# A change to a kernel

A Trainium2 kernel in raw Bass. Each change is traced through the code before it is run; then its result is given, and at the end why.

## The inputs

From the reference program:

~~~python
D_MODEL = 1024
BATCH = 1
SEQ = 256
DEPTH = 4
DEC_BATCH = 1
DEC_SEQ = 64
PAST_LEN = 128
CHUNK = 64
N_MIXERS = 3
N_A = (DEPTH + 2) // 3
N_B = (DEPTH + 1) // 3
N_C = DEPTH // 3
NORM_EPS = 1e-6
ROPE_THETA = 500000.0
Q_BLOCK = 128
A_HEADS = 16
A_HEAD_DIM = 64
A_KV_HEADS = 2
A_ROT = A_HEAD_DIM // 4
IDX_HEADS = 8
IDX_DIM = 64
IDX_ROT = IDX_DIM // 4
TOPK_MAX = 256
A_O_Q = A_HEADS * A_HEAD_DIM
A_O_K = A_O_Q + A_KV_HEADS * A_HEAD_DIM
A_O_V = A_O_K + A_KV_HEADS * A_HEAD_DIM
A_O_QI = A_O_V + IDX_HEADS * IDX_DIM
A_O_KI = A_O_QI + IDX_DIM
A_IN = A_O_KI + IDX_HEADS
B_HEAD_DIM = 64
B_HEADS = D_MODEL // B_HEAD_DIM
B_DECAY_LORA = 64
B_ICL_LORA = 64
B_GATE_LORA = 128
B_GN_EPS = 64e-5
C_HEADS = 16
C_NOPE = 64
C_ROPE = 32
C_V = 64
C_Q_RANK = 512
C_KV_RANK = 256
C_IN = C_Q_RANK + C_KV_RANK + C_ROPE
D_FF = 2816
CONV_W = 3
kernel_name = 'hybrid_dsa_rwkv7_mla_convffn_step'
F32 = jnp.float32
~~~

The reference program's inputs, by name, type and shape:

~~~text
x_prompt: float32 [1, 256, 1024]
x_sample: float32 [1, 64, 1024]
cache_a_k: float32 [2, 1, 128, 2, 64]
cache_a_v: float32 [2, 1, 128, 2, 64]
cache_a_idx: float32 [2, 1, 128, 64]
state_b_wkv: float32 [1, 1, 16, 64, 64]
state_b_shift: float32 [1, 1, 1024]
cache_c_latent: float32 [1, 1, 128, 256]
cache_c_rope: float32 [1, 1, 128, 32]
state_ffn_conv: float32 [4, 1, 2, 5632]
n_mix: float32 [4, 1024]
n_ffn: float32 [4, 1024]
n_final: float32 [1024]
a_w_in: float32 [2, 1024, 1864]
a_w_out: float32 [2, 1024, 1024]
b_mu: float32 [1, 6, 1024]
b_w_rkv: float32 [1, 3, 1024, 1024]
b_w0: float32 [1, 1024]
b_w1: float32 [1, 1024, 64]
b_w2: float32 [1, 64, 1024]
b_a0: float32 [1, 1024]
b_a1: float32 [1, 1024, 64]
b_a2: float32 [1, 64, 1024]
b_g1: float32 [1, 1024, 128]
b_g2: float32 [1, 128, 1024]
b_k_k: float32 [1, 1024]
b_k_a: float32 [1, 1024]
b_r_k: float32 [1, 16, 64]
b_ln_w: float32 [1, 1024]
b_ln_b: float32 [1, 1024]
b_w_out: float32 [1, 1024, 1024]
c_w_in: float32 [1, 1024, 800]
c_g_q: float32 [1, 512]
c_g_kv: float32 [1, 256]
c_w_uq: float32 [1, 512, 1536]
c_w_ukv: float32 [1, 256, 2048]
c_w_out: float32 [1, 1024, 1024]
f_w_up: float32 [4, 1024, 5632]
f_w_conv: float32 [4, 3, 5632]
f_b_conv: float32 [4, 5632]
f_w_down: float32 [4, 2816, 1024]
~~~

## The kernel

This version passes the check below. Parts that the changes do not touch are left out, as marked.

~~~python
from contextlib import ExitStack
import numpy as np
import concourse.bass as bass
from concourse import mybir
F32 = mybir.dt.float32
F32R = mybir.dt.float32r
ALU = mybir.AluOpType
ACT = mybir.ActivationFunctionType
D, KD = 1024, 8
SEQ, DEC, PAST = 256, 64, 128
T = DEC + SEQ
KEYS = PAST + T
DEPTH, DFF = 4, 2816
NF = DFF // 128
TG = T + 2
# ... lines 16 to 19 left out
REPLACED, INVALID, OFF = -3.3e38, -2.0e38, -1e30
# ... lines 21 to 25 left out
VOFF, _n = {}, 0
for _name, _rows in VECS:
    VOFF[_name] = _n
    _n += _rows
NVEC = _n
VGROUPS = -(-NVEC // 128)
# ... lines 32 to 40 left out
def constants():
# ... lines 42 to 56 left out
    def tables(rot):
        half = rot // 2
# ... lines 59 to 61 left out
    def rotate(rot, base, n, m):
        p = np.zeros((n, m), np.float32)
        half = rot // 2
# ... lines 65 to 114 left out
        self.layer = None
# ... lines 116 to 120 left out
def build(nc, i_, o_):
# ... lines 122 to 131 left out
    for layer in range(DEPTH):
# ... lines 133 to 169 left out
        for m, half in DOWN_ORDER:
# ... lines 171 to 180 left out
    with ExitStack() as ctx:
        base = [-(-nc.sbuf_base // 64) * 64]
        def at(name, shape, dt, offset):
            return nc.alloc_sbuf_tensor_at(name, shape, dt, offset=offset)
        def size(shape):
            b = 4
            for x in shape[1:]:
                b *= x
            return -(-b // 64) * 64
        def sb(name, shape, dt=F32):
            t = at(name, shape, dt, base[0])
            base[0] += size(shape)
            return t
        def sem(name):
            return ctx.enter_context(nc.semaphore(name))
        xT = sb("xT", [128, KD, T])
        con = sb("con", [128, NCONST])
        V = sb("V", [128, VGROUPS * 128])
        raw_at = base[0]
        raw = [sb(f"raw{j}", [128, SLOT]) for j in range(2)]
        hi = [sb(f"hi{j}", [128, SLOT], F32R) for j in range(2)]
        lo = [sb(f"lo{j}", [128, SLOT], F32R) for j in range(2)]
# ... lines 203 to 208 stand in the diff
        rms_at = base[0]
        rms = sb("rms", [128, T])
        rstd = sb("rstd", [128, T])
        xn = sb("xn", [128, 2, T])
# ... lines 213 to 215 left out
        def region(start):
            pos = [start]
            def take(name, shape, dt=F32):
                t = at(name, shape, dt, pos[0])
                pos[0] += size(shape)
# ... lines 221 to 230 left out
        xin = take("xin", [128, 3, D])
# ... lines 232 to 238 left out
        ust = take("ust", [128, 2, 2, 2 * NF])
# ... lines 240 to 247 left out
        PT = take("PT", [128, 1024])
# ... lines 249 to 267 left out
        SC = take("SC", [128, 576])
        SW = take("SW", [128, 576])
# ... lines 270 to 292 left out
        LATH, LATL = (take(nm, [128, 2, KEYS], F32R) for nm in ("LATH", "LATL"))
        take = region(over)
        HN = take("HN", [128, KD, T])
        XX = take("XX", [128, KD, T])
        AR = take("AR", [128, 2, KD, T])
        LW, R = AR[:, 0, :, :], AR[:, 1, :, :]
        MX = LW
        K = take("K", [128, KD, T])
        A = take("A", [128, KD, T])
        VV = take("VV", [128, KD, T])
        over_s = over + 7 * size([128, KD, T])
        take = region(over_s + size([128, KD, T]))
        G = take("G", [128, KD, T])
# ... lines 306 to 324 left out
        JJ = [at(f"JJ{par}", [128, 2, PAIRS, 2 * CHUNK], F32, spots[par][0]) for par in range(2)]
        KBt = [at(f"KBt{par}", [128, 2, PAIRS, CHUNK], F32, spots[par][1]) for par in range(2)]
        UV = [at(f"UV{par}", [128, 2, PAIRS, CHUNK], F32, spots[par][1] + 2 * PART_B) for par in range(2)]
        KB = at("KB", [128, PAIRS, 2 * CHUNK], F32, x_at + PART_B)
        SSi = chunk_parts("SSi", sq_at)
        RH, X1, DT, Z0, Z1 = (chunk_parts(nm, over + PART_B * z) for z, nm in enumerate(("RH", "X1", "DT", "Z0", "Z1")))
        HT = chunk_parts("HT", x_at)
# ... lines 332 to 339 left out
        psum = [ctx.enter_context(nc.psum_tensor(f"bank{b}", [128, 512], F32)) for b in range(8)]
        w_raw = [sem("w_raw0"), sem("w_raw1")]
        (w_hi, w_lo, mm_done, con_in, vec_in, x_in, cache_in, stored) = map(
            sem, "w_hi w_lo mm_done con_in vec_in x_in cache_in stored".split())
        (vt_ready, v_copied, xt_ready, x_done, sq_done, ssq_done, ms_done, rms_done, xn_done) = map(
            sem, "vt_ready v_copied xt_ready x_done sq_done ssq_done ms_done rms_done xn_done".split())
        (u_evac, c2_done, hist_done, ust_done, ffn_step, silu_done, g_done, ust_turned, ust_copied) = map(
            sem, "u_evac c2_done hist_done ust_done ffn_step silu_done g_done ust_turned ust_copied".split())
        (tile_evac, perm_done, cos_done, rope_done, turned, turned_in, rows_out, dots_done, relu_done, score_done,
         mask_done, mask_copied) = map(sem, ("tile_evac perm_done cos_done rope_done turned turned_in rows_out dots_done "
                                             "relu_done score_done mask_done mask_copied").split())
        (qk_done, max_done, exp_done, prob_done, pt_turned, pt_act, pt_dve, pv_done, oh_done, ol_done) = map(
            sem, "qk_done max_done exp_done prob_done pt_turned pt_act pt_dve pv_done oh_done ol_done".split())
        rows_turned = sem("rows_turned")
        (swap_done, dve_c, act_c, pool_c, pads_set, y_turned, y_copied, xh_done, rstd_done, u_raw, cosr_done, rows_scaled) = map(
            sem, "swap_done dve_c act_c pool_c pads_set y_turned y_copied xh_done rstd_done u_raw cosr_done rows_scaled".split())
        NORMS = [("in", 8)]
        for layer in range(DEPTH):
# ... lines 358 to 360 left out
        norm_base = np.cumsum([0] + [n for _, n in NORMS]).tolist()
        norm_of, k_ = {}, 1
        for layer in range(DEPTH):
# ... lines 364 to 369 left out
        norm_final = k_ - 1
        x_norms = [j for j, (_, n) in enumerate(NORMS) if n == 8]
        xs_of = {j: s for s, j in enumerate(x_norms)}
        class Chain:
            def __init__(self, eng, s):
                self.eng, self.s, self.n = eng, s, 0
            def __call__(self, ins):
                ins.then_inc(self.s, 1)
                self.n += 1
                self.eng.wait_ge(self.s, self.n)
        def gain(j, k):
            name, layer = j
            return vcol(name, layer * 8 + k if name != "n_final" else k)
        GAIN = {}
        for layer in range(DEPTH):
            GAIN[norm_of[layer, "mix"]] = ("n_mix", layer)
            GAIN[norm_of[layer, "ffn"]] = ("n_ffn", layer)
        GAIN[norm_final] = ("n_final", 0)
        TILES = ((0, 64), (64, 128), (192, 128))
        (mix_done, rkv_evac, lora_in, lora_mid, lora_act, lora_out, lora_evac, shift_set, shift_turned, shift_out) = map(
            sem, "mix_done rkv_evac lora_in lora_mid lora_act lora_out lora_evac shift_set shift_turned shift_out".split())
        (mx_done, lora_mix, mix_raw, mix_hi, cc_done, decay_done, kk_sq, hs_done, hs_root, hs_inv, fanned, kk_used, gain_done, keys_done, bonus_in, bonus_out) = map(
            sem, "mx_done lora_mix mix_raw mix_hi cc_done decay_done kk_sq hs_done hs_root hs_inv fanned kk_used gain_done keys_done bonus_in bonus_out".split())
# ... lines 393 to 398 stand in the diff
        PREP = ("J0", "J1", "J2", "J3", "T0", "T1", "vt0", "vt1")
        PE_ORDER = [(nm, 0) for nm in ("s0", "mT", "m") + PREP]
        for c in range(CHUNKS + 1):
# ... lines 402 to 445 left out
        def _(sp):
            sp.dma_start(con[:, :], i_["const"]).then_inc(con_in, 16)
            xs, xp = i_["x_sample"][0], i_["x_prompt"][0]
            sp.dma_start(xin[0:64, 0, :], xs).then_inc(x_in, 16)
            sp.dma_start(xin[:, 1, :], xp[0:128]).then_inc(x_in, 16)
            sp.dma_start(xin[:, 2, :], xp[128:256]).then_inc(x_in, 16)
# ... lines 452 to 456 left out
            def wait_free(n):
                if not isinstance(n, int) or n >= 2:
                    sp.wait_ge(w_hi, n - 1)
                    sp.wait_ge(w_lo, n - 1)
            n = 0
            while n < N:
                s = slabs[n]
                if s.kind == "up":
                    layer = s.layer
                    w = i_["f_w_up"][layer]
                    with sp.Fori(0, NF // 2) as i:
                        for j in range(2):
                            wait_free(i * 2 + (n + j))
                            dst = raw[(n + j) % 2][:, 0:2048].rearrange("p (k w) -> p k w", w=256)
                            for h in range(2):
                                src = w[:, bass.ds((i * 2 + j) * 128 + h * DFF, 128)].rearrange("(k p) n -> p k n", p=128)
                                sp.dma_start(dst[:, :, h * 128:h * 128 + 128], src).then_inc(w_raw[(n + j) % 2], 16)
                    n += NF
                else:
                    wait_free(n)
                    if s.kind == "out" and s.layer == 1 and s.idx == 0:
                        sp.wait_ge(rec_pe, PE_AT["q", CHUNKS - 1])
                        taken(sp, "p8", CHUNKS - 1)
                    if s.kind == "out" and s.layer == 1 and s.idx == 1:
# ... lines 481 to 486 stand in the diff
        for layer in range(DEPTH):
            R0[layer], E0[layer], Q0[layer], ROWS_BEFORE[layer] = r_, e_, q_, w_
            mixer = layer % 3
# ... lines 490 to 494 left out
        XN = {j: 8 * z for z, j in enumerate(j for j in x_norms if j != norm_of[1, "mix"])}
        def norm_next(layer):
            return norm_of[layer + 1, "mix"] if layer + 1 < DEPTH else norm_final
        LATE = {j for j in XN if j != norm_final}
        @block.gpsimd
        def _(pool):
            chain = Chain(pool, pool_c)
            stores = [0]
            def store(dst, src):
                pool.dma_start(dst, src).then_inc(stored, 16)
                stores[0] += 1
# ... lines 506 to 517 left out
            def squares(j, n_tiles=8):
                for k in range(n_tiles):
                    c = norm_base[j] + k + 1
                    pool.wait_ge(sq_done, c)
                    if k == 0:
                        if j:
                            pool.wait_ge(ms_done, j)
                        pool.tensor_copy(ssq[:, :], sq[:, (c - 1) % 2, :]).then_inc(ssq_done, 1)
                    else:
                        pool.wait_ge(ssq_done, c - 1)
                        pool.tensor_tensor(ssq[:, :], ssq[:, :], sq[:, (c - 1) % 2, :], ALU.add).then_inc(ssq_done, 1)
            squares(0)
            def split_lo(n, first, end):
# ... lines 531 to 533 left out
                for part in range(first, end):
                    c_ = slice(w_ * part, w_ * part + w_)
                    ins = pool.tensor_tensor(lo[n % 2][:, c_], raw[n % 2][:, c_], hi[n % 2][:, c_].bitcast(F32), ALU.subtract)
                if end == 4:
                    ins.then_inc(w_lo, 1)
            def rope(q, t_count, cos, sin, dst, rows=128):
# ... lines 540 to 542 left out
                c_, s_ = qcos[0:rows, q % 2, :], qsin[0:rows, q % 2, :]
                pool.tensor_tensor(c_, qraw[0:rows, q % 2, :], cos, ALU.mult).then_inc(cos_done, 1)
# ... lines 545 to 547 left out
                pool.tensor_tensor(dst, c_, s_, ALU.add).then_inc(rope_done, 1)
            def ffn(layer):
# ... lines 550 to 553 left out
                for j in range(2):
                    ins = pool.memset(upad[:, j, :, 66:68], 0.0)
                ins.then_inc(pads_set, 1)
                pool.wait_ge(rstd_done, norm_of[layer, "ffn"] + 1)
                def step(f, j, first):
                    if not first:
                        pool.wait_ge(ffn_step, (f + (F0 - 2)) * 6 + 4)
                    pool.tensor_copy(upad[:, j, :, 0:2], st[:, :, :, bass.ds(f, 1)].rearrange("p r h f -> p h (r f)")
                                     ).then_inc(hist_done, 1)
                    pool.wait_ge(u_raw, f + (F0 + 1))
                    for c, n_ in ((0, 64), (64, SEQ)):
                        cols_ = slice(c + 2 + 2 * (c > 0), c + 2 + 2 * (c > 0) + n_)
                        ins = pool.tensor_tensor(upad[:, j, :, cols_], upad[:, j, :, cols_],
                                                 rstd[:, c:c + n_].rearrange("p (o n) -> p o n", o=1).to_broadcast([128, 2, n_]), ALU.mult)
                    ins.then_inc(u_evac, 1)
                    pool.wait_ge(u_evac, f + (F0 + 1))
                    for seg, c in ((0, 64), (1, TG)):
                        ins = pool.tensor_copy(
                            ust[:, seg, :, :].rearrange("p r (h f) -> p h r f", h=2)[:, :, :, bass.ds(f, 1)].rearrange("p h r f -> p h (r f)"),
                            upad[:, j, :, c:c + 2])
                    ins.then_inc(ust_done, 1)
                for j in range(2):
                    step(j, j, True)
# ... lines 577 to 583 stand in the diff
                for dst, src in ((L1[:, :, 0:64], i_["b_w1"][0].rearrange("(k p) n -> p k n", p=128)),
                                 (L1[:, :, 64:128], i_["b_a1"][0].rearrange("(k p) n -> p k n", p=128)),
                                 (L1[:, :, 128:256], i_["b_g1"][0].rearrange("(k p) n -> p k n", p=128)),
                                 (L2[0:64, 0, :], i_["b_w2"][0]), (L2[64:128, 0, :], i_["b_a2"][0]), (L2[:, 1, :], i_["b_g2"][0])):
                    pool.dma_start(dst, src).then_inc(lora_in, 16)
                pool.wait_ge(shift_out, 1)
                for z, name in enumerate(("b_shift_sample", "b_shift_prompt")):
                    store(o_[name][0, 0].rearrange("(k q) -> k q", q=128), shot[8 * z:8 * z + 8, :])
                state = i_["state_b_wkv"][0, 0].rearrange("(q e) i j -> e i q j", e=2)
                for m in range(KD):
# ... lines 594 to 596 left out
                    chain(pool.tensor_tensor(K[:, m, :], K[:, m, :], sq[:, m % 2, :], ALU.mult))
# ... lines 598 to 658 left out
            for layer in range(DEPTH):
                mixer, inst = layer % 3, layer // 3
                if mixer == 0:
                    if inst:
                        pool.wait_ge(x_done, 8 * xs_of[norm_of[layer, "mix"]] + 8)
# ... lines 664 to 670 left out
                    pool.tensor_tensor(sinr[:, :], C("sin_a"), rstd[:, :], ALU.mult).then_inc(cosr_done, 1)
# ... lines 672 to 676 left out
                    for z, (c, n_) in enumerate(TILES):
# ... lines 678 to 684 left out
                        store(dst[2], KIo[0:n_, z, :])
# ... lines 686 to 694 left out
                    squares(norm_of[layer, "ffn"])
                elif mixer == 1:
                    pool_rwkv(layer)
                    squares(norm_of[layer, "ffn"])
                else:
                    pool_mla(layer)
                    squares(norm_of[layer, "ffn"])
                ffn(layer)
                pool.wait_ge(ust_copied, layer + 1)
# ... lines 704 to 712 stand in the diff
        def _(pe):
            ident, ones = C("ident"), C("ones")
            def ready(n):
# ... lines 716 to 719 left out
            def product(out, n, c0, xh, xl, m=128, start=True, stop=True, before=None):
                wh, wl = parts(n)
                kt = slabs[n].kt
                for k in range(kt):
# ... lines 724 to 728 left out
                    last = pe.matmul(out, b, xh(k), start=False, stop=(stop and k == kt - 1))
                last.then_inc(mm_done, 1)
            def x_ready(j):
                return lambda k: pe.wait_ge(xn_done, XN[j] + k + 1)
            def turn(out, in_):
                n_ = in_.shape[0]
                return pe.transpose(out, in_, ident[0:n_, 0:n_])
            def mean_square(j):
                pe.wait_ge(ssq_done, norm_base[j + 1])
                pe.matmul(psum[7][:, 0:T], ones, ssq[:, :], start=True, stop=True).then_inc(ms_done, 1)
            pe.wait_ge(con_in, 16)
            pe.wait_ge(vec_in, 16 * vec_loads[0])
            for g in range(VGROUPS):
# ... lines 742 to 744 left out
                turn(psum[2 + g % 2][:, 0:n_], vrows[0:n_, g, :]).then_inc(vt_ready, 1)
            pe.wait_ge(x_in, 48)
            for k in range(KD):
                if k >= 2:
                    pe.wait_ge(x_done, k - 1)
                for z, (c, n_) in enumerate(TILES):
                    last = turn(psum[k % 2][:, c:c + n_], xin[0:n_, z, k * 128:(k + 1) * 128])
                last.then_inc(xt_ready, 1)
            def qk(q, qt, kt_of, kdim):
# ... lines 754 to 759 left out
                for e in range(2):
                    last = pe.matmul(psum[5][64 * e:64 * e + 64, 0:192], qt(e)[:, 0:64], kt_of(e)[:, 0:192], start=True, stop=True)
                last.then_inc(qk_done, 1)
            def turn_probs(q):
# ... lines 764 to 774 left out
                turn(psum[7][0:64, 384:512], L[:, 896:960]).then_inc(pt_turned, 1)
            def values(q, vals):
# ... lines 777 to 790 left out
                for e in range(2):
                    vs = vals(e)[1]
                    last = pe.matmul(outs[e][:, 0:64], vs, PT[0:64, 896 + 64 * e:960 + 64 * e], start=False, stop=True,
                                     skip_group_check=True)
                last.then_inc(pv_done, 1)
            def mixer_out(layer, xh, xl, wait):
# ... lines 797 to 799 left out
                for m in range(KD):
# ... lines 801 to 803 left out
                    if m >= 2:
                        pe.wait_ge(x_done, xb + m - 1)
                    product(psum[4 + m % 2][:, 0:T], n, 128 * (m % 2), xh, xl)
            def ffn(layer):
                F0 = NF * layer
                u0, d0 = first_slab[layer, "up"], first_slab[layer, "down"]
                jn = norm_of[layer, "ffn"]
                def up(f, n, j, first, before=None):
                    pe.wait_ge(w_lo, f + (u0 + 1))
                    if not first:
                        pe.wait_ge(u_raw, f + (F0 - 1))
                    for h in range(2):
                        product(psum[2 * j + h][:, 0:T], n, 128 * h, lambda k: XH[:, k, :], lambda k: XL[:, k, :],
                                before=before if h == 0 else None)
                        if before and h == 0:
                            mean_square(jn)
                for j in range(2):
                    up(j, u0 + j, j, True, x_ready(jn) if j == 0 else None)
                with pe.Fori(1, NF // 2) as i:
                    for j in range(2):
                        up(i * 2 + j, u0 + j, j, False)
                xb = 8 * xs_of[norm_next(layer)]
                def down_half(n_ready, n, j, half, before=None):
# ... lines 827 to 837 stand in the diff
                pe.wait_ge(g_done, F0 + 21)
# ... lines 839 to 851 stand in the diff
                E, Rb, Q = E0[layer], R0[layer], Q0[layer]
                slab_of = [0, 0, 0, 1, 1, 2, 2, 3, 3] + [4 + j // 2 for j in range(8)]
                col_of = [0, 128, 136, 0, 128, 0, 128, 0, 128] + [128 * (j % 2) for j in range(8)]
                def project(t):
# ... lines 856 to 859 left out
                    product(psum[q_bank(t)][:, 0:T], n, col_of[t], lambda k: XH[:, k, :],
                            lambda k: XL[:, k, :], before=x_ready(jn) if t == 0 else None)
                    if t == 0:
                        mean_square(jn)
# ... lines 864 to 866 left out
                for g in range(2):
                    turn(psum[3][:, 128 * g:128 * g + 128], ck[:, g, :, :].rearrange("p u d -> p (u d)"))
                turn(psum[3][:, 256:384], ci[:, :, :].rearrange("p u d -> p (u d)")).then_inc(turned, 1)
                pe.wait_ge(rope_done, Rb + 3)
                pe.wait_ge(rows_scaled, inst + 1)
                for z, (c, n_) in enumerate(TILES):
# ... lines 873 to 877 left out
                    turn(b[0:n_, 320:448], WIf[:, c:c + n_]).then_inc(rows_turned, 1)
# ... lines 879 to 913 left out
            def pe_rwkv(layer):
# ... lines 915 to 918 left out
                for a in range(3):
                    r_ = (slice(0, 64), slice(64, 128), slice(0, 128))[a]
                    c_ = (slice(0, 64), slice(64, 128), slice(128, 256))[a]
                    for k in range(KD):
                        pe.wait_ge(lora_mix, KD * a + k + 1)
                        last = pe.matmul(psum[4 + a][r_, 0:T], L1[:, k, c_], (LW, A, K)[a][:, k, :], start=(k == 0), stop=(k == KD - 1))
# ... lines 925 to 980 left out
                def heads(name, c, lhs, rhs, opens=True, closes=True):
                    out = bank_free(name, c) if opens else bank_of(name, c)
                    for q in range(PAIRS):
                        for r_ in HALF:
                            last = pe.matmul(out[r_, col(q)], lhs[r_, q, :], rhs[r_, q, :], start=opens and (closes or q == 0),
                                             stop=closes, skip_group_check=True)
                    last.then_inc(rec_pe if closes else rec_begun, 1)
                def turn_heads(name, c, src):
                    out = bank_free(name, c)
                    for q in range(PAIRS):
                        for r_ in HALF:
                            last = pe.matmul(out[r_, col(q)], src[r_, q, :], ident[r_, r_], start=True, stop=True, skip_group_check=True)
# ... lines 993 to 998 left out
                def joint(c):
                    pe.wait_ge(kb_done, c + 1)
                    for g in range(2):
                        out = [bank_free(f"J{2 * g + e}", c) for e in range(2)]
                        for q in range(4 * g, 4 * g + 4):
                            for e, r_ in enumerate(HALF):
                                last = pe.matmul(out[e][:, 128 * (q % 4):128 * (q % 4) + 128].rearrange("p (a n) -> p a n", a=2),
# ... lines 1006 to 1009 left out
                def turns(c):
                    out = [bank_free(f"T{e}", c) for e in range(2)]
                    for q in range(PAIRS):
                        for e, r_ in enumerate(HALF):
                            last = pe.transpose(out[e][:, col(q)], KB[r_, q, :], ident[r_, r_])
# ... lines 1015 to 1017 left out
                    for q in range(PAIRS):
                        for e, r_ in enumerate(HALF):
                            last = pe.transpose(out[e][0:64, col(q)], VV[r_, q, 64 * c:64 * c + 64], ident[r_, r_])
                            if q == PAIRS - 1:
                                last.then_inc(rec_pe, 1)
                def right_values(c):
# ... lines 1024 to 1026 left out
                    for q in range(PAIRS):
                        for e, r_ in enumerate(HALF):
                            last = pe.matmul(out[r_, col(q)], JJ[par][0:64, e, q, 0:64], UV[par][0:64, e, q, :],
# ... lines 1030 to 1050 left out
                def state_and_rows(c):
# ... lines 1052 to 1056 left out
                    for q in range(PAIRS):
                        for e, r_ in enumerate(HALF):
                            last = pe.matmul(out[r_, col(q)], KBt[par][:, e, q, :], UV[par][:, e, q, :], start=True, stop=True,
                                             skip_group_check=True)
# ... lines 1061 to 1066 left out
                    for q in range(PAIRS):
                        for e, r_ in enumerate(HALF):
                            last = pe.matmul(out[r_, col(q)], JJ[par][:, e, q, 64:128], UV[par][:, e, q, :], start=(c == 1), stop=True,
                                             skip_group_check=True)
# ... lines 1071 to 1074 left out
                def rows_turn(c):
                    pe.wait_ge(y_normed, c + 1)
                    turn_heads("yt", c, YN)
# ... lines 1078 to 1143 left out
            def pe_mla(layer):
                s0, jn = first_slab[layer, "mix"], norm_of[layer, "mix"]
                E, Rb, Q = E0[layer], R0[layer], Q0[layer]
                def rows_turn():
                    pe.wait_ge(latf_done, 2)
                    pe.wait_ge(rope_done, Rb + 1)
                    pe.wait_ge(rms_done, norm_of[layer, "ckv"] + 1)
                    pe.wait_ge(mla_cached, 1)
                    for z, (c, n_) in enumerate(TILES):
                        b = psum[(7, 6, 4)[z]]
                        for k in range(2):
                            turn(b[0:n_, 128 * k:128 * k + 128], LATF[:, k, PAST + c:PAST + c + n_])
                        turn(b[0:n_, 256:352], KPE[:, c:c + n_]).then_inc(rows_turned, 1)
# ... lines 1157 to 1177 left out
                for j in range(2):
# ... lines 1179 to 1181 left out
                    for st, c in enumerate((0, 128, 192, 320)):
# ... lines 1183 to 1185 left out
                        for k in range(2):
# ... lines 1187 to 1189 left out
                            last = pe.matmul(b[:, 0:512], LATL[:, k, c:c + 128], vh, start=False, stop=(k == 1))
                        last.then_inc(mm_done, 1)
# ... lines 1192 to 1222 left out
                for p in range(PAIRS):
# ... lines 1224 to 1226 left out
                    def vals(e):
                        c = slice(64 * (2 * p + e), 64 * (2 * p + e) + 64)
# ... lines 1229 to 1231 left out
                        project(2 * p + 8)
                        project(2 * p + 9)
                mixer_out(layer, lambda k: OH[:, k, :], lambda k: OL[:, k, :], lambda: pe.wait_ge(ol_done, Q + PAIRS))
# ... lines 1235 to 1247 stand in the diff
            def split_hi(n, n_expr=None, raw_count=None):
                s_ = slabs[n]
                act.wait_ge(w_raw[n % 2], raw_after[n] if raw_count is None else raw_count)
# ... lines 1251 to 1256 left out
                act.activation(hi[n % 2][:, 0:w_], raw[n % 2][:, 0:w_], ACT.Copy).then_inc(w_hi, 1)
            def squares(j, src, count):
                for k in range(NORMS[j][1]):
                    square(j, k, src(k), count(k))
            def square(j, k, src, wait):
                wait()
                c = norm_base[j] + k + 1
                if c > 2:
                    act.wait_ge(ssq_done, c - 2)
                act.activation(sq[:, (c - 1) % 2, :], src, ACT.Square).then_inc(sq_done, 1)
            def root(j):
                act.wait_ge(ms_done, j + 1)
                n_ = 128.0 * NORMS[j][1]
                act.activation(rms[:, :], psum[7][:, 0:T], ACT.Sqrt, bias=eps_col, scale=1.0 / n_).then_inc(rms_done, 1)
            eps_col = C("eps")[:, 0:1]
            act.wait_ge(con_in, 16)
            for g in range(VGROUPS):
                n_ = min(128, NVEC - 128 * g)
                act.wait_ge(vt_ready, g + 1)
                act.copy(V[:, 128 * g:128 * g + n_], psum[2 + g % 2][:, 0:n_]).then_inc(v_copied, 1)
            for k in range(KD):
                square(0, k, xT[:, k, :], lambda: act.wait_ge(x_done, k + 1))
            split_hi(0)
            def exps(q):
                act.wait_ge(max_done, q + 1)
                for u, (a, b) in enumerate(UNITS):
                    ins = act.activation(LS(q)[:, a:b], LS(q)[:, a:b], ACT.Exp, scale=-1.0,
                                         bias=negmax[:, slot(q), u:u + 1], accum_out=sums[:, slot(q), u:u + 1])
                ins.then_inc(exp_done, 1)
            def pt_copy(q):
# ... lines 1287 to 1290 left out
                act.copy(PT[0:64, 896:1024], psum[7][0:64, 384:512]).then_inc(pt_act, 1)
            def out_hi(q, p):
                act.wait_ge(pv_done, q + 1)
                act.copy(OH[:, p, :], psum[2][:, 0:T]).then_inc(oh_done, 1)
            def mixer_out(layer):
                s0, j = first_slab[layer, "out"], norm_of[layer, "ffn"]
                xb = 8 * xs_of[j]
                for m in range(KD):
                    if m % 2 == 0:
                        split_hi(s0 + m // 2 + 1)
                    square(j, m, xT[:, m, :], lambda: act.wait_ge(x_done, xb + m + 1))
            def ffn(layer):
                F0 = NF * layer
                u0, d0 = first_slab[layer, "up"], first_slab[layer, "down"]
                jn = norm_next(layer)
# ... lines 1306 to 1312 left out
                def step(f, j, n_later, raw_count, mm_free, first, tile0):
# ... lines 1314 to 1317 left out
                    for h in range(2):
                        act.copy(upad[:, j, h, 2:66], ps[h][:, 0:64])
                        ins = act.copy(upad[:, j, h, 68:TG + 2], ps[h][:, 64:T])
                    ins.then_inc(u_raw, 1)
# ... lines 1322 to 1326 left out
                    w_ = VOFF["f_w_conv"] + (layer * 3 + 2) * 44
                    b_ = VOFF["f_b_conv"] + layer * 44
                    for h in range(2):
                        ins = act.activation(conv[:, j, h, :], upad[:, j, h, 2:TG + 2], ACT.Identity,
                                             scale=V[:, bass.ds(f + (w_ + NF * h), 1)], bias=V[:, bass.ds(f + (b_ + NF * h), 1)])
                    ins.then_inc(c2_done, 1)
# ... lines 1333 to 1335 left out
                with act.Fori(1, NF // 2 - 1) as i:
# ... lines 1337 to 1339 left out
                for j in range(2):
                    n = u0 + NF - 2 + j
                    step(NF - 2 + j, j, n + 2, raw_after[n + 2], done_after[n], False, False)
                split_hi(d0 + 2)
# ... lines 1344 to 1349 stand in the diff
                        if n > d0 + 3 and n < N:
                            split_hi(n, mm2 and mm2(half), raw2 and raw2(half))
                    c = m + norm_base[jn]
# ... lines 1353 to 1358 stand in the diff
                if layer:
# ... lines 1360 to 1365 stand in the diff
                             lambda half: (i - 1) * 32 + raw_after[d0 + 2 * (2 + j) + half + 1],
# ... lines 1367 to 1373 stand in the diff
                E, Rb, Q = E0[layer], R0[layer], Q0[layer]
                firsts = {0: 0, 3: 1, 5: 2, 7: 3, 11: 5, 13: 6}
                done = done_after[s0 - 1] if s0 else 0
                def evac(t):
# ... lines 1378 to 1384 left out
                    elif t == 4:
# ... lines 1386 to 1392 left out
                    act.copy(dst, psum[q_bank(t)][:, 0:T]).then_inc(tile_evac, 1)
                for t in range(9):
                    evac(t)
                for z, (c, n_) in enumerate(TILES):
# ... lines 1397 to 1401 left out
                    act.copy(WI[0:n_, z, :], b[0:n_, 440:448]).then_inc(rows_out, 1)
# ... lines 1403 to 1593 left out
            def act_mla(layer):
# ... lines 1595 to 1601 left out
                for t in range(7):
# ... lines 1603 to 1610 left out
                    if t == 3:
                        act.wait_ge(perm_done, 1)
                        act.copy(qraw[0:96, Rb % 2, :], psum[3][0:96, 0:T]).then_inc(placed, 1)
                        root(nkv)
                def rows_copy():
                    for z, (c, n_) in enumerate(TILES):
                        act.wait_ge(rows_turned, ROWS_BEFORE[layer] + z + 1)
                        b = psum[(7, 6, 4)[z]]
                        act.copy(lato[0:n_, z, :], b[0:n_, 0:256])
                        act.copy(ropeo[0:n_, z, :], b[0:n_, 256:352]).then_inc(rows_out, 1)
                    act.wait_ge(rstd_done, nkv + 1)
                    root(nq)
# ... lines 1623 to 1655 left out
                        if p in (0, 2):
                            split_hi(s0 + 8 + p // 2)
                        head(2 * p + 9)
                mixer_out(layer)
# ... lines 1660 to 1670 stand in the diff
            def split_lo(n, count=None):
                s_ = slabs[n]
                dve.wait_ge(w_hi, n + 1 if count is None else count)
# ... lines 1674 to 1676 left out
            def scale_of(j):
                dve.wait_ge(rms_done, j + 1)
                dve.reciprocal(rstd[:, :], rms[:, :]).then_inc(rstd_done, 1)
                dve.wait_ge(rstd_done, j + 1)
            def x_parts(j, k, c=None):
                c = k if c is None else c
                x, xh, xl = (t_[:, bass.ds(c, 1), :].rearrange("p o n -> p (o n)") for t_ in (xT, XH, XL))
                name, l_ = GAIN[j]
                g_ = V[:, bass.ds(c + (VOFF[name] + 8 * l_), 1)]
                dve.wait_ge(x_done, c + (8 * xs_of[j] + 1))
                dve.tensor_scalar(xh, x, g_, None, ALU.mult).then_inc(xh_done, 1)
                dve.wait_ge(xh_done, c + (XN[j] + 1))
                dve.scalar_tensor_tensor(out=xl, in0=x, scalar=g_, in1=xh.bitcast(F32), op0=ALU.mult, op1=ALU.subtract).then_inc(xn_done, 1)
            for k in range(KD):
                dve.wait_ge(xt_ready, k + 1)
                dve.tensor_copy(xT[:, k, :], psum[k % 2][:, 0:T]).then_inc(x_done, 1)
# ... lines 1693 to 1702 left out
            def maxima(q, masks, scale):
# ... lines 1704 to 1709 left out
                for u, (a, b) in enumerate(UNITS):
                    ins = dve.tensor_tensor_reduce(LS(q)[:, a:b], src[u], masks[u], -scale, 3.0e38, ALU.add, ALU.min,
                                                   negmax[:, slot(q), u:u + 1])
                ins.then_inc(max_done, 1)
            def probs(q):
                dve.wait_ge(exp_done, q + 1)
                chain(dve.reciprocal(rsum[:, slot(q), 0:5], sums[:, slot(q), 0:5]))
                for u, (a, b) in enumerate(UNITS):
                    ins = dve.tensor_scalar(LS(q)[:, a:b], LS(q)[:, a:b], rsum[:, slot(q), u:u + 1], None, ALU.mult)
                ins.then_inc(prob_done, 1)
# ... lines 1720 to 1727 left out
            def mixer_out(layer):
                s0 = first_slab[layer, "out"]
                for m in range(KD):
# ... lines 1731 to 1733 left out
                    dve.tensor_tensor(xT[:, m, :], xT[:, m, :], psum[4 + m % 2][:, 0:T], ALU.add).then_inc(x_done, 1)
                    x_parts(norm_of[layer, "ffn"], m)
            def ffn(layer):
# ... lines 1737 to 1765 left out
                with dve.Fori(1, NF // 2 - 1) as i:
# ... lines 1767 to 1772 left out
                jn = norm_next(layer)
                def down(m, k, hi_count, mm_count):
                    for half in range(2):
                        n = d0 + 2 * k + half + 1
                        if n > d0 + 3 and n < N:
                            split_lo(n, hi_count and hi_count(half))
                    dve.wait_ge(mm_done, mm_count)
                    x = xT[:, bass.ds(m, 1), :].rearrange("p o n -> p (o n)")
                    ps = psum[4 + k % 2]
                    dve.tensor_tensor(x[:, 0:64], x[:, 0:64], ps[:, 0:64], ALU.add)
# ... lines 1783 to 1788 stand in the diff
                with dve.Fori(1, KD // 2 - 1) as i:
                    for j in range(2):
                        down(i * 2 + j, 2 + j, lambda half: i * 4 + (d0 + 2 * j + half + 2),
                             i * 4 + (done_after[d0 + 2 * j + 1]))
                for m in (KD - 2, KD - 1):
                    down(m, m, None, done_after[d0 + 2 * m + 1])
            def dsa(layer):
# ... lines 1796 to 1798 left out
                for r in range(7):
                    if r in lo_at:
                        split_lo(s0 + lo_at[r])
                    if r == 0:
                        scale_of(norm_of[layer, "mix"])
                    if r == 4:
                        dve.wait_ge(tile_evac, E + 5)
                        dve.tensor_tensor(WIf[:, :], WIf[:, :], rstd[:, :], ALU.mult)
                        dve.tensor_tensor(VTf[:, :], VTf[:, :], rstd[:, :], ALU.mult).then_inc(rows_scaled, 1)
# ... lines 1808 to 1814 left out
                for h in range(8):
# ... lines 1816 to 1818 left out
                    for z, n_, a, b in parts:
                        w_ = WI[0:n_, wi_of[z], h:h + 1]
                        if h == 0:
                            ins = dve.tensor_scalar(SC[0:n_, a:b], relu[0:n_, 0, a:b], w_, None, ALU.mult)
                        else:
                            ins = dve.scalar_tensor_tensor(out=SC[0:n_, a:b], in0=relu[0:n_, h % 2, a:b], scalar=w_,
                                                           in1=SC[0:n_, a:b], op0=ALU.mult, op1=ALU.add)
                    ins.then_inc(score_done, 1)
# ... lines 1827 to 1830 left out
                for r in range(8):
                    live = parts if r < 6 else parts[:2]
                    for z, n_, a, b in live:
                        ins = dve.max(top8[0:n_, z, :], SW[0:n_, a:b])
                    chain(ins)
                    for z, n_, a, b in live:
                        ins = dve.match_replace(SW[0:n_, a:b], top8[0:n_, z, :], SW[0:n_, a:b], REPLACED)
# ... lines 1838 to 1864 left out
            def dve_rwkv(layer):
# ... lines 1866 to 1868 left out
                for k in range(KD):
                    ins = dve.scalar_tensor_tensor(out=HN[:, k, :], in0=xT[:, k, :], scalar=gain(GAIN[j], k), in1=rstd[:, :],
# ... lines 1871 to 2008 left out
                def gated_rows(c):
                    cols_ = slice(64 * c, 64 * c + 64)
                    ins = dve.tensor_tensor(YS[:, :, :], ready("yt", c), G[:, :, cols_], ALU.mult)
# ... lines 2012 to 2135 left out
                    out_lo(Q + p, p)
                    if p in (1, 3):
                        split_lo(s0 + 8 + p // 2)
                mixer_out(layer)
# ... lines 2140 to 2151 stand in the diff
          "c_w_in", "c_g_q", "c_g_kv", "c_w_uq", "c_w_ukv", "c_w_out", "f_w_up", "f_w_conv", "f_b_conv", "f_w_down"]
_OUTS = [("y_prompt", (1, 256, 1024)), ("y_sample", (1, 64, 1024)), ("a_k_prompt", (2, 1, 256, 2, 64)),
         ("a_k_sample", (2, 1, 64, 2, 64)), ("a_v_prompt", (2, 1, 256, 2, 64)), ("a_v_sample", (2, 1, 64, 2, 64)),
# ... lines 2155 to 2158 left out
def kernel(**inputs):
# ... lines 2160 to 2162 left out
    arrays, ins, outs = {}, {}, {}
    for name in _NAMES:
        a = np.ascontiguousarray(inputs[name])
        arrays[f"in_{name}"] = a
        ins[name] = nc.dram_tensor(f"in_{name}", a.shape, F32, kind="ExternalInput").ap()
    arrays["in_const"] = constants()
    ins["const"] = nc.dram_tensor("in_const", arrays["in_const"].shape, F32, kind="ExternalInput").ap()
    for name, shape in _OUTS:
        outs[name] = nc.dram_tensor(f"out_{name}", shape, F32, kind="ExternalOutput").ap()
# ... lines 2172 to 2174 left out
~~~

## The check

Each version is built for the chip and then run in the instruction-level simulator with its race detector on. The run must end, and the outputs must be finite and agree with the reference within bounds. A version can fail by a data race, a semaphore race, a deadlock, NaN or inf, wrong values, a read of memory that it has not written, or a refusal by the build. The simulator fills memory that was never written with NaN and refuses most reads of bytes that still belong to an earlier tile.

## Change 1, to the kernel above

~~~diff
--- before.py
+++ after.py
@@ -203,6 +203,9 @@
         x_at = base[0]
         XH = sb("XH", [128, KD, T], F32R)
         XL = sb("XL", [128, KD, T], F32R)
+        XG = at("XG", [128, 2, T], F32, x_at)
+        yrows = at("yrows", [128, 3, D], F32, x_at + size([128, 2, T]))
+        yscale = at("yscale", [128, 6], F32, x_at + size([128, 2, T]) + size([128, 3, D]))
         sq_at = base[0]
         sq = sb("sq", [128, 2, T])
         ssq = sb("ssq", [128, T])
@@ -393,6 +396,8 @@
         (state_in, rec_begun, rec_pe, rec_act, rec_dve, kb_done, p0_done, iqt_done, y_sq, y_var, y_root, y_normed, y_parts) = map(
             sem, "state_in rec_begun rec_pe rec_act rec_dve kb_done p0_done iqt_done y_sq y_var y_root y_normed y_parts".split())
         state_stored, gate_done = sem("state_stored"), sem("gate_done")
+        row_ms, row_rms, row_scale, y_scaled, y_sample_scaled, y_tail_scaled, y_stored = map(
+            sem, "row_ms row_rms row_scale y_scaled y_sample_scaled y_tail_scaled y_stored".split())
         (placed, cqn_done, lat_parts, mla_turned, mla_cached, kc_rope, latf_done) = map(
             sem, "placed cqn_done lat_parts mla_turned mla_cached kc_rope latf_done".split())
         CHUNKS = 5
@@ -481,6 +486,10 @@
                         taken(sp, "h", CHUNKS - 1)
                     load(n)
                     n += 1
+            for z, scaled in ((1, y_scaled), (2, y_tail_scaled), (0, y_sample_scaled)):
+                sp.wait_ge(scaled, 2)
+                sp.dma_start(o_["y_sample"][0] if z == 0 else o_["y_prompt"][0, 128 * (z - 1):128 * z], yrows[0:TILES[z][1], z, :]).then_inc(y_stored, 16)
+            sp.wait_ge(y_stored, 48)
         A_ROPE = (0, 1, 3, 5, 6, 7, 8, 9, 10, 11, 12, 13, 14, 15, 16)
         R0, E0, Q0, ROWS_BEFORE = {}, {}, {}, {}
         r_, e_, q_, w_ = 0, 0, 0, 0
@@ -577,7 +586,7 @@
                 with pool.Fori(1, NF // 2) as i:
                     for j in range(2):
                         step(i * 2 + j, j, False)
-                squares(norm_next(layer))
+                squares(norm_next(layer), 7 if norm_next(layer) == norm_final else 8)
             def pool_rwkv(layer):
                 s0 = first_slab[layer, "mix"]
                 pool.wait_ge(x_done, 8 * xs_of[norm_of[layer, "mix"]] + 8)
@@ -704,9 +713,6 @@
                 for z, name in enumerate(("ffn_sample", "ffn_prompt")):
                     store(o_[name][layer, 0].rearrange("r (c q) -> (r c) q", q=128), uout[0:88, z, :])
                 STORES_AT[layer + 1] = stores[0]
-            for z, (c, n_) in enumerate(TILES):
-                pool.wait_ge(y_copied, KD)
-                store(o_["y_sample"][0] if z == 0 else o_["y_prompt"][0, 128 * (z - 1):128 * z], xin[0:n_, z, :])
             pool.wait_ge(stored, 16 * stores[0])
             pool.wait_ge(state_stored, 32)
         @block.tensor
@@ -827,11 +833,31 @@
                     pe.wait_ge(w_lo, n_ready)
                     product(psum[4 + j][:, 0:TG], n, 0, lambda k: GH[:, 11 * half + k, :],
                             lambda k: GL[:, 11 * half + k, :], start=(half == 0), stop=(half == 1), before=before)
-                def down(m, j):
+                last = norm_next(layer) == norm_final
+                def rows_turn(m, j, first=False):
+                    pe.wait_ge(xn_done, m + (XN[norm_final] + 1))
+                    if not first:
+                        pe.wait_ge(y_copied, m + -1)
+                    for z, (c, n_) in enumerate(TILES):
+                        ins = turn(psum[j][0:n_, 128 * z:128 * z + 128], XG[:, j, c:c + n_])
+                    ins.then_inc(y_turned, 1)
+                def down(m, j, first=False):
                     for half in range(2):
                         if half == 0:
                             pe.wait_ge(x_done, m + (xb - 1))
                         down_half(m * 2 + (d0 + half + 1), d0 + 2 * j + half, j, half)
+                        if half == 0 and last:
+                            rows_turn(m + -1, 1 - j, first)
+                def row_sums():
+                    spans = [slice(0, 128), slice(64, 192), slice(192, 320)]
+                    pe.wait_ge(ssq_done, norm_base[norm_final] + 7)
+                    for z, c in enumerate(spans):
+                        pe.matmul(psum[7][:, z:z + 1], ssq[:, c], ones[:, 0:1], start=True, stop=False, skip_group_check=True)
+                    pe.wait_ge(sq_done, norm_base[norm_final] + 8)
+                    for z, c in enumerate(spans):
+                        ins = pe.matmul(psum[7][:, z:z + 1], sq[:, (norm_base[norm_final] + 7) % 2, c], ones[:, 0:1], start=False, stop=True,
+                                        skip_group_check=True)
+                    ins.then_inc(row_ms, 1)
                 pe.wait_ge(g_done, F0 + 11)
                 down_half(d0 + 1, d0, 0, 0)
                 down_half(d0 + 2, d0 + 1, 1, 0)
@@ -839,13 +865,20 @@
                 down_half(d0 + 3, d0 + 2, 0, 1, lambda k: k == 10 and pe.wait_ge(g_done, F0 + 22))
                 pe.wait_ge(ust_done, F0 + NF)
                 for z in range(2):
-                    last = turn(psum[6][0:88, 128 * z:128 * z + 128], ust[:, z, :, :].rearrange("p r c -> p (r c)"))
-                last.then_inc(ust_turned, 1)
+                    ins = turn(psum[6][0:88, 128 * z:128 * z + 128], ust[:, z, :, :].rearrange("p r c -> p (r c)"))
+                ins.then_inc(ust_turned, 1)
                 down_half(d0 + 4, d0 + 3, 1, 1)
-                with pe.Fori(1, KD // 2) as i:
+                if last:
+                    rows_turn(0, 0, True)
+                    down(2, 0, True)
+                    down(3, 1)
+                with pe.Fori(2 if last else 1, KD // 2) as i:
                     for j in range(2):
                         down(i * 2 + j, j)
-                if norm_next(layer) not in LATE:
+                if last:
+                    rows_turn(KD - 1, 1)
+                    row_sums()
+                elif norm_next(layer) not in LATE:
                     mean_square(norm_next(layer))
             def dsa(layer):
                 inst, s0, jn = layer // 3, first_slab[layer, "mix"], norm_of[layer, "mix"]
@@ -1235,13 +1268,6 @@
             for layer in range(DEPTH):
                 (dsa, pe_rwkv, pe_mla)[layer % 3](layer)
                 ffn(layer)
-            for k in range(KD):
-                pe.wait_ge(xn_done, XN[norm_final] + k + 1)
-                if k >= 2:
-                    pe.wait_ge(y_copied, k - 1)
-                for z, (c, n_) in enumerate(TILES):
-                    last = turn(psum[k % 2][0:n_, 128 * z:128 * z + 128], xn[:, k % 2, c:c + n_])
-                last.then_inc(y_turned, 1)
         @block.scalar
         def _(act):
             chain = Chain(act, act_c)
@@ -1344,6 +1370,12 @@
                 f_par[0] = 1
                 activate(NF)
                 xb = 8 * xs_of[jn]
+                last = jn == norm_final
+                def rows_copy(m, j):
+                    act.wait_ge(y_turned, m + 1)
+                    c_ = bass.ds(m * 128, 128)
+                    act.copy(yrows[0:64, 0, c_], psum[j][0:64, 0:128])
+                    act.copy(yrows[:, 1:3, c_], psum[j][:, 128:384].rearrange("p (z q) -> p z q", z=2)).then_inc(y_copied, 1)
                 def down(m, k, raw2, mm2, sq_wait):
                     for half in range(2):
                         n = d0 + 2 * k + half + 1
@@ -1353,6 +1385,8 @@
                     act.wait_ge(x_done, m + (xb + 1))
                     act.wait_ge(ssq_done, c - 1)
                     act.activation(sq[:, (norm_base[jn] + k) % 2, :], xT[:, bass.ds(m, 1), :].rearrange("p o n -> p (o n)"), ACT.Square).then_inc(sq_done, 1)
+                    if last and not isinstance(m, int):
+                        rows_copy(m + -1, 1 - k % 2)
                 split_hi(d0 + 3)
                 down(0, 0, None, None, None)
                 act.wait_ge(ust_turned, layer + 1)
@@ -1360,6 +1394,8 @@
                     act.wait_ge(stored, 16 * STORES_AT[layer])
                 act.copy(uout[0:88, :, :], psum[6][0:88, 0:256].rearrange("p (z q) -> p z q", z=2)).then_inc(ust_copied, 1)
                 down(1, 1, None, None, None)
+                if last:
+                    rows_copy(0, 0)
                 with act.Fori(1, KD // 2 - 1) as i:
                     for j in range(2):
                         down(i * 2 + j, 2 + j,
@@ -1367,7 +1403,18 @@
                              lambda half: (i - 1) * 4 + done_after[d0 + 2 * (2 + j) + half - 1], None)
                 for m in (KD - 2, KD - 1):
                     down(m, m, None, None, None)
-                if jn not in LATE:
+                    if last and m == KD - 2:
+                        rows_copy(KD - 3, 1)
+                        rows_copy(KD - 2, 0)
+                if last:
+                    act.wait_ge(row_ms, 1)
+                    act.activation(yscale[:, 0:3], psum[7][:, 0:3], ACT.Sqrt, bias=eps_col, scale=1.0 / D).then_inc(row_rms, 1)
+                    act.wait_ge(row_scale, 1)
+                    act.wait_ge(y_copied, KD - 1)
+                    act.activation(yrows[:, 2, 0:896], yrows[:, 2, 0:896], ACT.Copy, scale=yscale[:, 5:6]).then_inc(y_tail_scaled, 1)
+                    act.wait_ge(y_turned, KD)
+                    act.activation(yrows[:, 2, 896:D], psum[1][:, 256:384], ACT.Copy, scale=yscale[:, 5:6]).then_inc(y_tail_scaled, 1)
+                elif jn not in LATE:
                     root(jn)
             def dsa(layer):
                 inst, s0 = layer // 3, first_slab[layer, "mix"]
@@ -1660,11 +1707,6 @@
             for layer in range(DEPTH):
                 (dsa, act_rwkv, act_mla)[layer % 3](layer)
                 ffn(layer)
-            for k in range(KD):
-                act.wait_ge(y_turned, k + 1)
-                c_ = slice(128 * k, 128 * k + 128)
-                act.copy(xin[0:64, 0, c_], psum[k % 2][0:64, 0:128])
-                act.copy(xin[:, 1:3, c_], psum[k % 2][:, 128:384].rearrange("p (z q) -> p z q", z=2)).then_inc(y_copied, 1)
         @block.vector
         def _(dve):
             chain = Chain(dve, dve_c)
@@ -1783,6 +1825,12 @@
                     dve.tensor_tensor(x[:, 64:T], x[:, 64:T], ps[:, 66:TG], ALU.add).then_inc(x_done, 1)
                     if jn in LATE:
                         x_parts(jn, None, m)
+                    if jn == norm_final:
+                        if not (isinstance(m, int) and m < 2):
+                            dve.wait_ge(y_turned, m + -1)
+                        dve.wait_ge(x_done, m + (8 * xs_of[jn] + 1))
+                        g_ = V[:, bass.ds(m + VOFF["n_final"], 1)]
+                        dve.tensor_scalar(XG[:, k % 2, :], x, g_, None, ALU.mult).then_inc(xn_done, 1)
                 split_lo(d0 + 3)
                 for m in range(2):
                     down(m, m, None, done_after[d0 + 2 + m])
@@ -2140,12 +2188,15 @@
             for layer in range(DEPTH):
                 (dsa, dve_rwkv, dve_mla)[layer % 3](layer)
                 ffn(layer)
-            scale_of(norm_final)
-            for k in range(KD):
-                if k >= 2:
-                    dve.wait_ge(y_turned, k - 1)
-                dve.scalar_tensor_tensor(out=xn[:, k % 2, :], in0=xT[:, k, :], scalar=gain(GAIN[norm_final], k), in1=rstd[:, :],
-                                         op0=ALU.mult, op1=ALU.mult).then_inc(xn_done, 1)
+            dve.wait_ge(row_rms, 1)
+            dve.reciprocal(yscale[:, 3:6], yscale[:, 0:3]).then_inc(row_scale, 1)
+            dve.wait_ge(row_scale, 1)
+            dve.wait_ge(y_copied, KD - 1)
+            for z, n_, scaled in ((1, 128, y_scaled), (0, 64, y_sample_scaled)):
+                g_ = yscale[0:n_, 3 + z:4 + z]
+                dve.tensor_scalar(yrows[0:n_, z, 0:896], yrows[0:n_, z, 0:896], g_, None, ALU.mult).then_inc(scaled, 1)
+                dve.wait_ge(y_turned, KD)
+                dve.tensor_scalar(yrows[0:n_, z, 896:D], psum[1][0:n_, 128 * z:128 * z + 128], g_, None, ALU.mult).then_inc(scaled, 1)
 _NAMES = ["x_prompt", "x_sample", "cache_a_k", "cache_a_v", "cache_a_idx", "state_b_wkv", "state_b_shift", "cache_c_latent",
           "cache_c_rope", "state_ffn_conv", "n_mix", "n_ffn", "n_final", "a_w_in", "a_w_out", "b_mu", "b_w_rkv", "b_w0",
           "b_w1", "b_w2", "b_a0", "b_a1", "b_a2", "b_g1", "b_g2", "b_k_k", "b_k_a", "b_r_k", "b_ln_w", "b_ln_b", "b_w_out",
~~~

### Trace

1. The hunks in order.
 - Allocation: `XG`, `yrows` and `yscale` are laid over `x_at`, under `XH`/`XL`.
 - Semaphores: seven new ones.
 - SP: three output DMAs from `yrows`, gated by `y_scaled`, `y_tail_scaled` and `y_sample_scaled`, then `y_stored`.
 - Pool: `squares` runs 7 tiles for the final norm, and the output stores from `xin` go.
 - PE: `rows_turn` into banks 0/1 from `XG`, `row_sums` into bank 7, down(2) and down(3) unrolled in the last layer, and the `ust` turns renamed to `ins`. The final turn loop goes.
 - ACT: `rows_copy` into `yrows`, the square root on `psum[7][:, 0:3]`, and scaling of z=2. The old copies go.
 - DVE: writes `XG` inside `down`, then the reciprocal and the scaling of z=1 and z=0. The old scaling loop goes.

2. Bytes. `XG` is 2·320·4 = 2560, `yrows` 3·1024·4 = 12288 and `yscale` 24 padded to 64. The sum is 14912. `XH` and `XL` take 10240 each, 20480 together, so the views stay inside and do not overlap one another.

3. Do the views overwrite `XH`/`XL` while the last up products read them? DVE writes `XG` in down(0) only after `dve.wait_ge(mm_done, mm_count)` with `done_after[d0 + 2]`, a PE product after every up product. `rows_copy(0, 0)` waits `y_turned`, which follows `xn_done`. The Trainium skill's TensorE page says matmuls complete in program order, so the overlay is ordered. `x_parts` no longer writes there, because `norm_final` is not in `LATE`.

4. PE trips in the last layer. `rows_turn(0, 0, True)` waits `xn_done` ≥ XN+1 and writes bank 0. down(2, 0, True) runs half 0, then `rows_turn(1, 1, True)` on fresh bank 1. down(3, 1) runs `rows_turn(2, 0)` and waits `y_copied` ≥ 1, so row 0 has left bank 0. The middle trip i=2, j=0 gives down(4) with `rows_turn(3, 1)` and `y_copied` ≥ 2, so row 1 has left bank 1. The last trip, down(7), holds `rows_turn(6, 0)` with `y_copied` ≥ 5. After it `rows_turn(7, 1)` waits for 6, covering row 5 in bank 1. Banks 0 to 3 had been emptied by ACT before `g_done` reached F0+22, which PE has waited for.

5. Does unrolling upset the slab numbers? down(2,0) passes w_lo count d0+5 for slab d0+4, and names slab d0+0 for parity and shape, as the loop did. `Fori(2, 4)` then covers 4 to 7. Counts agree.

6. `XG` reuse on DVE: m=2 waits `y_turned` ≥ 1, m=5 waits 4, m=7 waits 6. Each means the turn of row m-2 from the same half finished. The increments of `xn_done` number 8, as before, and `k % 2` matches PE's `j`. The own wait on `x_done` covers the read of `x`.

7. Can ACT and PE block each other? `rows_copy(6, 0)` runs before ACT's down(7) and waits `y_turned` ≥ 7. That turn sits in PE down(7) after half 0, slab d0+14. Slab d0+14 is split by ACT in down(6), where n is d0+13 and d0+14. Only slab d0+15 is split in ACT's down(7), and PE needs it after the turn. In a middle trip, copy of row m-1 needs slab d0+2m, split in ACT down(m-1). Each wait therefore has a producer already reachable, and no cycle appears.

8. Pool and the last square. Pool ends at `ssq_done` = base+7, and ACT's square for m=7 waits base+6. It writes `sq[:, (base + 7) % 2]`, and PE reads the same half after `sq_done` ≥ base+8. Seven tiles in `ssq` plus one in `sq` make eight. The spans 0:128, 64:192 and 192:320 match `TILES` by partition. All 128 rows of the three columns are written, so the square root reads no unwritten bytes.

9. The accumulation in bank 7. First loop: `pe.matmul(psum[7][:, z:z + 1], ssq[:, c], ones[:, 0:1], start=True, stop=False, skip_group_check=True)` for z=0, 1, 2. Second loop: the same columns with `start=False, stop=True`. Are three groups open in one bank safe when each begins with `start=True`? The Trainium skill's PSUM page says a first_mm matmul clears the written bits over the whole 2 KiB bank on each quadrant it writes, and M=128 writes all four.
 - z=0: bits cleared, column 0 set.
 - z=1: bits cleared, column 1 set, column 0 now clear.
 - z=2: bits cleared, column 2 set, columns 0 and 1 clear.
 - Second loop, z=0 and z=1: bit clear, so the product overwrites the seven-tile sum with tile 7's sum alone.
 - Second loop, z=2: bit set, so it adds and gives all eight tiles.
 `skip_group_check=True` removes the group check for these matmuls. The passing `heads` starts an open group with `start=opens and (closes or q == 0)`, once per half, which fits the same rule.

10. Consequence. `scale=1.0 / D` still divides by 1024, so the mean square for z=0 and z=1 is about one eighth of the true one. The reciprocal root is about √8 ≈ 2.8 times too large. `y_sample` and the first 128 rows of `y_prompt` are scaled by it, finite but far off. Rows 128 to 255 of the prompt come out right. This happens on every schedule.

11. The tail. DVE reads `psum[1]` columns 128:256 and 0:128 while ACT reads 256:384, both after `y_turned` ≥ 8, with nothing between them. The PSUM page counts reads by two engines of one bank and quadrant as a collision. Both accesses are reads, so no bytes conflict. Whether the detector reports this pair is not shown, and it depends on timing. It remains a possible second fault.

12. Stores: each of the three scaled semaphores gets exactly two increments, and SP waits for 2 on each. `y_stored` reaches 48 over three DMAs. In-place scaling of columns 0:896 waits `y_copied` ≥ 7, which covers rows 0 to 6. Column 896 onward comes directly from bank 1, holding row 7. These close.

13. Weighing: the lost partial sums in step 9 are certain and finite. The read-read bank overlap in step 11 is only possible and may go unreported. The expected failure is an output mismatch in `y_sample` and half of `y_prompt`.

Verdict before the run: it gives wrong values (chance of passing: 4 in 100).

### Result

The version failed with a data race.

~~~text
PsumBankConflict: PSUM bank conflict (core 0): DVE READ(bank1) and the earlier Activation READ(bank1) both use PSUM bank 1, partitions 0-31, and nothing orders them: the earlier instruction is Activation instruction #1461 and engine DVE is only synchronized with Activation instructions through #1459.
Prior Instruction I-13088 : ACT Activation wait:S[y_turned]>=8 out=[dt.float32@yrows_61_set+2944:[[3072, 128], [1, 128]]] in=[dt.float32@bank1_set+256:[[512, 128], [1, 128]], 0, dt.float32@yscale_62_set+5:[[6, 128], [1, 1]], 0] func=ActivationFunctionType.Copy  update:S[y_tail_scaled]++1
Current Instruction I-16188 : DVE TensorScalarPtr wait:S[y_turned]>=8 out=[dt.float32@yrows_61_set+1920:[[3072, 128], [1, 128]]] in=[dt.float32@bank1_set+128:[[512, 128], [1, 128]], dt.float32@yscale_62_set+4:[[6, 128], [1, 1]]] op0=AluOpType.mult reverse0=False op1=AluOpType.bypass reverse1=False apply_transpose=False is_tensor_scalar_addr=False is_scalar_tensor_tensor=False is_tensor_tensor_scan=False negate_second_output=False  update:S[y_scaled]++1
~~~

## Trying a fix

Step 11 found this pair. I-13088 is ACT's tail copy of bank1 columns 256:384 and I-16188 is DVE's `z=1` tail at column 128; both carry `y_turned>=8`, and DVE knows ACT only through #1459, not #1461. A wait between the engines is needed. Step 9's start flags in bank 7 need mending too.

~~~diff
--- before.py
+++ after.py
@@ -853,5 +853,5 @@
                     pe.wait_ge(ssq_done, norm_base[norm_final] + 7)
                     for z, c in enumerate(spans):
-                        pe.matmul(psum[7][:, z:z + 1], ssq[:, c], ones[:, 0:1], start=True, stop=False, skip_group_check=True)
+                        pe.matmul(psum[7][:, z:z + 1], ssq[:, c], ones[:, 0:1], start=(z == 0), stop=False, skip_group_check=True)
                     pe.wait_ge(sq_done, norm_base[norm_final] + 8)
                     for z, c in enumerate(spans):
@@ -1414,4 +1414,5 @@
                     act.activation(yrows[:, 2, 0:896], yrows[:, 2, 0:896], ACT.Copy, scale=yscale[:, 5:6]).then_inc(y_tail_scaled, 1)
                     act.wait_ge(y_turned, KD)
+                    act.wait_ge(y_sample_scaled, 2)
                     act.activation(yrows[:, 2, 896:D], psum[1][:, 256:384], ACT.Copy, scale=yscale[:, 5:6]).then_inc(y_tail_scaled, 1)
                 elif jn not in LATE:
~~~

DVE's second increment of `y_sample_scaled` follows both its bank 1 reads, so ACT's read comes last. DVE needs only `row_rms`, `y_copied` at 7 and `y_turned` at 8, all produced before ACT's new wait, so no cycle forms. In bank 7 only `z=0` clears the bits; columns 1 and 2 are then overwritten and all three add tile 7. The main risk is a further fault behind the race, such as a left-out use of the overlaid bytes. Chance of passing: 88 in 100.

The patched version passed the check.

The pass confirms that one wait orders both of DVE's bank 1 reads before ACT's; the patched version was not run on a chip. It cures the conflict and gives up the overlap of ACT's last copy with DVE's scaling of z=1 and z=0. The `start=(z == 0)` hunk was not run alone. "DVE needs only" is false: the tail also has `dve.wait_ge(row_scale, 1)`, on DVE's own increment. No other place to mend shows.

## Why change 1 failed

The rule that decides the case is on the Trainium skill's PSUM page: two engines must be kept apart by bank and quadrant, disjoint columns and pure reads included. Before the change ACT alone copied the turned rows out, so no second engine read them in their banks. A chip would be harmed whenever the reads overlap: that page measured ScalarE-read with VectorE-read raising `PSUM_COLLISION` and returning mostly wrong data. This program's overlap on a chip is not run.

The trace in hindsight. Step 11 named the pair, then weighed it wrongly: "Both accesses are reads, so no bytes conflict. Whether the detector reports this pair is not shown, and it depends on timing." The run reports it as a data race, and the missing order is a property of the code. The detector asks for that order, not for an overlap in time. Step 13 repeated the error by calling the conflict "only possible" and ranking it second. It also left out that wrong values appear only when outputs are compared, after both reads.

Steps 9 and 10 rest on the skill's rule for `first_mm` and on three `start=True` matmuls in one bank. The patched version has `start=(z == 0)`, so that fault is absent there. Its effect on values in the failing version is not run, since the conflict ended the run first.

To carry over. When a change lets two engines use one PSUM bank, check that waits order their accesses to each shared quadrant, reads and disjoint columns included; a common wait on the producer does not order them.
